# A change to a kernel

A Trainium2 kernel in Tile for eight cores. Each change is traced through the code before it is run; then its result is given, and at the end why.

## The inputs

From the reference program:

~~~python
D_MODEL = 1024
BATCH = 1
SEQ = 256
DEPTH = 2
CHUNK = 64
PLE_DIM = 256
EPS = 1e-6
N_EVEN = (DEPTH + 1) // 2
N_ODD = DEPTH // 2
MIX_WIDTH = D_MODEL
A_HEADS = 8
A_HEAD_DIM = MIX_WIDTH // 2 // A_HEADS
A_WIDTH = A_HEADS * A_HEAD_DIM
GMLP_BLOCK = 128
B_WIDTH = MIX_WIDTH - A_WIDTH
CONV_W = 3
AB_IN = 2 * A_WIDTH + 3 * B_WIDTH
C_HEAD_DIM = 128
C_HEADS = D_MODEL // C_HEAD_DIM
C_WIDTH = C_HEADS * C_HEAD_DIM
D_FF = ((8 * D_MODEL // 3 + 127) // 128) * 128
N_EXPERTS = 8
TOP_K = 2
E_FF = 7 * D_MODEL // 2
kernel_name = "hybrid_gmlp_shortconv_hgrn2_moe_trunk"
_drawn_inputs = setup_float32
def setup_float32(seed: int = 0) -> dict:
    key = jax.random.key(0)
    ks = iter(jax.random.split(key, 32))
    f32 = jnp.float32
    def nrm(shape, scale):
        return jax.random.normal(next(ks), shape, f32) * scale
    return {
        "x": nrm((BATCH, SEQ, D_MODEL), 1.0),
        "p": nrm((DEPTH, BATCH, SEQ, PLE_DIM), 1.0),
        "norm_g": 1.0 + nrm((DEPTH, 4, D_MODEL), 0.1),
        "w_in_ab": nrm((N_EVEN, D_MODEL, AB_IN), D_MODEL ** -0.5),
        "a_ln_g": 1.0 + nrm((N_EVEN, A_WIDTH), 0.1),
        "a_ln_b": nrm((N_EVEN, A_WIDTH), 0.1),
        "a_ws": nrm((N_EVEN, A_HEADS, GMLP_BLOCK, GMLP_BLOCK), GMLP_BLOCK ** -0.5),
        "a_bs": 1.0 + nrm((N_EVEN, A_HEADS, GMLP_BLOCK), 0.1),
        "b_conv": nrm((N_EVEN, CONV_W, B_WIDTH), CONV_W ** -0.5),
        "w_out_ab": nrm((N_EVEN, MIX_WIDTH, D_MODEL), MIX_WIDTH ** -0.5),
        "ffn_w_gu": nrm((N_EVEN, D_MODEL, 2 * D_FF), D_MODEL ** -0.5),
        "ffn_w_down": nrm((N_EVEN, D_FF, D_MODEL), D_FF ** -0.5),
        "w_in_c": nrm((N_ODD, D_MODEL, 4 * C_WIDTH), D_MODEL ** -0.5),
        "lb_param": nrm((DEPTH, C_WIDTH), 0.5),
        "c_onorm_g": 1.0 + nrm((N_ODD, C_WIDTH), 0.1),
        "w_out_c": nrm((N_ODD, C_WIDTH, D_MODEL), C_WIDTH ** -0.5),
        "w_router": nrm((N_ODD, D_MODEL, N_EXPERTS), D_MODEL ** -0.5),
        "b_router": nrm((N_ODD, N_EXPERTS), 0.01),
        "e_w_gu": nrm((N_ODD, N_EXPERTS, D_MODEL, 2 * E_FF), D_MODEL ** -0.5),
        "e_w_down": nrm((N_ODD, N_EXPERTS, E_FF, D_MODEL), E_FF ** -0.5),
        "ple_w_proj": nrm((DEPTH, PLE_DIM, D_MODEL), PLE_DIM ** -0.5),
        "ple_w_gate": nrm((DEPTH, D_MODEL, D_MODEL), D_MODEL ** -0.5),
    }
def setup_float32(seed=0):
    import zlib
    import numpy as np
    out = dict(_drawn_inputs(seed))
    spreads = {}
    factors = {}
    for name, (base, spread) in spreads.items():
        noise = np.random.default_rng([zlib.crc32(name.encode()), seed]).standard_normal(out[name].shape)
        drawn = base * np.exp(spread * noise) if base else spread * noise
        out[name] = __import__('jax').numpy.asarray(drawn.astype(out[name].dtype))
    for name, factor in factors.items():
        out[name] = (out[name] * factor).astype(out[name].dtype)
    return out
def setup_inputs():
    return {k: jnp.asarray(v).astype(jnp.bfloat16) for k, v in setup_float32(0).items()}
~~~

## The kernel

This version passes the check below.

~~~python
import numpy as np
import ml_dtypes
from concourse import mybir
import concourse.bass as bass
BF = mybir.dt.bfloat16
F16 = mybir.dt.float16
F32 = mybir.dt.float32
ACT = mybir.ActivationFunctionType
ALU = mybir.AluOpType
EPS = 1e-6
SC = 1.0 / 32.0
CAP = 96
GROUPS = [list(range(8))]
LEVELS = [64, 32, 16, 8, 4, 2, 1]
def input_shard_spec():
    c8 = ("core_a", "core_b", "hbm")
    return {
        "e_w_gu": (None, c8, None, None),
        "e_w_down": (None, c8, None, None),
        "ffn_w_down": (None, c8, None),
    }
def _consts():
    ar = np.arange(128)
    cols = {}
    cols["ident"] = np.eye(128)
    cols["s1"] = (ar[:, None] == ar[None, :] - 1) * 1.0
    cols["s2"] = (ar[:, None] == ar[None, :] - 2) * 1.0
    cols["x1"] = (ar[:, None] == ar[None, :] + 127) * 1.0
    cols["x2"] = (ar[:, None] == ar[None, :] + 126) * 1.0
    m32 = np.arange(32)
    for b in range(2):
        cols[f"f{b}"] = ((ar[:, None] % 16 == m32[None, :] % 16) & (m32[None, :] // 16 == b)) * 1.0
    cols["tri"] = (ar[:, None] <= ar[None, :]) * 1.0
    cols["ones"] = np.ones((128, 128))
    cols["iota"] = np.tile(np.arange(256), (128, 1)) * 1.0
    ms = []
    for h in LEVELS:
        same = (ar[:, None] // (2 * h)) == (ar[None, :] // (2 * h))
        ms.append(same & ((ar[:, None] // h) % 2 == 0) & ((ar[None, :] // h) % 2 == 1))
    ms.append(ar[:, None] == ar[None, :])
    cols["mask"] = np.concatenate([m * 1.0 for m in ms], 1)
    off, o = {}, 0
    for k, v in cols.items():
        off[k] = (o, o + v.shape[1])
        o += v.shape[1]
    arr = np.concatenate(list(cols.values()), 1).astype(ml_dtypes.bfloat16)
    blk = ((ar[:, None] % 32) == (ar[None, :] % 32)).astype(np.float32)
    return arr, off, blk
def kernel(tc, ins, outs):
    nc = tc.nc
    pid = nc.sync.partition_id()
    out = outs[0]
    carr, coff, cblk = _consts()
    cten = nc.inline_tensor(carr, "consts_bf")
    bten = nc.inline_tensor(cblk, "consts_blk")
    V, S, T, G = nc.vector, nc.scalar, nc.tensor, nc.gpsimd
    from contextlib import ExitStack
    with ExitStack() as es:
        P = es.enter_context(tc.sbuf_pool(name="main", bufs=1))
        W = es.enter_context(tc.sbuf_pool(name="wts", bufs=1))
        PS = es.enter_context(tc.psum_pool(name="ps", bufs=8))
        def ps(shape, dt=F32, name="ps"):
            return PS.tile(shape, dt, name=name, tag="ps")
        cur = [P]
        def sb(shape, dt=F32, name=None, tag=None, bufs=1):
            return cur[0].tile(shape, dt, name=name, tag=tag or name, bufs=bufs)
        def sbm(shape, dt=F32, name=None, tag=None, bufs=1):
            return P.tile(shape, dt, name=name, tag=tag or name, bufs=bufs)
        phase = ExitStack()
        def next_phase(name):
            phase.close()
            cur[0] = phase.enter_context(tc.sbuf_pool(name=name, bufs=1, reuse_waits="tile"))
        def w16(name, shape):
            return W.tile(shape, BF, name=name, tag="w16", bufs=7)
        gate = [None]
        def ld(out, in_, eng=None):
            d = (eng or nc.sync).dma_start(out=out, in_=in_)
            if gate[0] is not None:
                tc.add_manual_dep(d.ins, gate[0].ins.name, mybir.DependencyInfo(mybir.DependencyClass.Sync, mybir.DependencyReason.DATA),
                                  reason="pace weight loads behind the exchange")
            return d
        next_phase("ph0")
        x_tok = sb([128, 2, 1024], BF, "x_tok")
        for b in range(2):
            ld(x_tok[:, b, :], ins["x"][0, b * 128:(b + 1) * 128, :])
        cst = sbm([128, carr.shape[1]], BF, "cst")
        csplit = coff["tri"][0]
        ld(cst[:, 0:csplit], cten[:, 0:csplit])
        ng_rows = sb([64, 128], BF, "ng_rows")
        ld(ng_rows[:], ins["norm_g"].rearrange("l i (k c) -> (l i k) c", c=128))
        w_ingu = w16("w_ingu", [128, 8, 1024])
        w_in, w_gu = w_ingu[:, :, 0:320], w_ingu[:, :, 320:1024]
        wab = ins["w_in_ab"][0].rearrange("(k p) n -> p k n", p=128)
        for j in range(5):
            ld(w_in[:, :, j * 64:(j + 1) * 64], wab[:, :, bass.ds(pid * 64 + j * 512, 64)])
        ws = sb([128, 128], BF, "ws")
        ld(ws[:], ins["a_ws"][0, bass.ds(pid, 1), :, :].rearrange("a i j -> (a i) j"))
        bs_b = sb([128, 1], BF, "bs_b")
        ld(bs_b[:], ins["a_bs"][0, bass.ds(pid, 1), :].rearrange("a (i o) -> (a i) o", o=1))
        lnr = sb([128, 5, 64], BF, "lnr")
        ld(lnr[:, 0, :], ins["a_ln_g"][0, bass.ds(pid * 64, 64)].partition_broadcast(128))
        ld(lnr[:, 1, :], ins["a_ln_b"][0, bass.ds(pid * 64, 64)].partition_broadcast(128))
        ld(lnr[:, 2:5, :], ins["b_conv"][0, :, bass.ds(pid * 64, 64)].partition_broadcast(128))
        ptok = sb([32, 2, 256], BF, "ptok")
        ld(ptok[:], ins["p"][:, 0, bass.ds(pid * 32, 32), :].rearrange("l m c -> m l c"))
        w_o = sb([128, 1024], BF, "w_o")
        ld(w_o[0:64], ins["w_out_ab"][0, bass.ds(pid * 64, 64)])
        ld(w_o[64:128], ins["w_out_ab"][0, bass.ds(pid * 64 + 512, 64)])
        proj = w16("proj", [128, 2, 2, 1024])
        ld(proj[:], ins["ple_w_proj"].rearrange("l (k p) n -> p l k n", p=128))
        blk = sbm([128, 128], F32, "blk")
        ld(blk[:], bten[:, :])
        fgu = ins["ffn_w_gu"][0].rearrange("(k p) n -> p k n", p=128)
        ld(w_gu[:, :, 0:352], fgu[:, :, bass.ds(pid * 352, 352)])
        gsp = sbm([128, 8, 256], BF, "gsp")
        for q in range(4):
            ld(gsp[q * 32:(q + 1) * 32], ins["norm_g"].rearrange("l i (q c) -> q (l i) c", q=4)[q].partition_broadcast(32))
        xs = sb([128, 256], BF, "xs")
        for q in range(4):
            ld(xs[q * 32:(q + 1) * 32, :], ins["x"][0, bass.ds(pid * 32, 32), q * 256:(q + 1) * 256])
        ld(w_gu[:, :, 352:704], fgu[:, :, bass.ds(pid * 352 + 2816, 352)])
        def C(k):
            a, b = coff[k]
            return cst[:, a:b]
        idh = sbm([128, 128], F16, "idh")
        V.tensor_copy(idh[:], C("ident"))
        w_dnc = w16("w_dnc", [128, 7168])
        w_dn = w_dnc[:, 0:3072].rearrange("p (k n) -> p k n", k=3)
        w_c = w_dnc[:, 3072:7168].rearrange("p (k j n) -> p k j n", k=8, j=4)
        w_pg0 = w16("w_pg0", [128, 8, 1024])
        w_pg1 = sbm([128, 8, 1024], BF, "w_pg1")
        w_oc = sbm([128, 1024], BF, "w_oc")
        lbt = sbm([128, 2], BF, "lbt")
        ong = sbm([128, 128], BF, "ong")
        w_r = sbm([128, 8, 8], BF, "w_r")
        b_r = sbm([32, 8], BF, "b_r")
        egu = ins["e_w_gu"][0, 0].rearrange("(k p) n -> p k n", p=128)
        edn = ins["e_w_down"][0, 0].rearrange("(f p) n -> p f n", p=128)
        egt, edt = {}, {}
        def load_egu(g, us=(0, 1)):
            if g not in egt:
                egt[g] = w16(f"egu{g}", [128, 8, 2, 512])
            for u in us:
                for hk in range(2):
                    ld(egt[g][:, hk * 4:hk * 4 + 4, u, :], egu[:, hk * 4:hk * 4 + 4, u * 3584 + g * 512:u * 3584 + (g + 1) * 512])
        def load_edn(g):
            n = 8 if g < 3 else 4
            edt[g] = w16(f"edn{g}", [128, n, 1024])
            for a in range(0, n, 4):
                ld(edt[g][:, a:a + 4, :], edn[:, g * 8 + a:g * 8 + a + 4, :])
        def loads_dn():
            ld(w_dn[:, 0:2, :], ins["ffn_w_down"][0, 0:256].rearrange("(k p) n -> p k n", p=128))
            ld(w_dn[0:96, 2, :], ins["ffn_w_down"][0, 256:352])
            ld(cst[:, csplit:], cten[:, csplit:])
        def loads_pg(w, l):
            for a in (0, 4):
                ld(w[:, a:a + 4], ins["ple_w_gate"][l].rearrange("(k p) n -> p k n", p=128)[:, a:a + 4])
        def loads_c():
            wcv = ins["w_in_c"][0].rearrange("(k p) n -> p k n", p=128)
            for j in range(4):
                ld(w_c[:, :, j, :], wcv[:, :, bass.ds(pid * 128 + j * 1024, 128)])
            ld(lbt[:], ins["lb_param"][:, bass.ds(pid * 128, 128)].rearrange("l c -> c l"))
            ld(ong[:], ins["c_onorm_g"][0, bass.ds(pid * 128, 128)].partition_broadcast(128))
            ld(w_oc[:], ins["w_out_c"][0, bass.ds(pid * 128, 128), :])
            ld(w_r[:], ins["w_router"][0].rearrange("(k p) e -> p k e", p=128))
            ld(b_r[:], ins["b_router"][0].partition_broadcast(32))
        rfm = sbm([128, 2, 1024], F16, "rfm")
        hg1 = sbm([128, 8, 8, 32], F16, "hg1")
        rf0 = rfm
        hg2 = hg1
        rfn = rfm
        hg3 = sbm([128, 8, 256], F16, "hg3")
        gts = sbm([128, 2], F32, "gts")
        rf1 = rf0
        fin = sbm([128, 8, 256], BF, "fin")
        cc = es.enter_context(tc.collective(
            replica_groups=GROUPS, sems=13,
            shared_outs=[t[:] for t in (rfm, hg1, hg3, gts, fin)]))
        nsem = [0]
        def xchg(dst, src, **kw):
            i = nsem[0]
            nsem[0] += 1
            inc = cc.remote_dma_broadcast_einops(dst, src, remote_sem=cc.sems[i], **kw)
            cc.wait_inc(cc.sems[i], inc, acquire=[dst])
        cnt = [0]
        def nm(s):
            cnt[0] += 1
            return f"{s}_{cnt[0]}"
        mhalf = sbm([128, 2], F32, "mhalf")
        V.memset(mhalf[:], -0.5)
        def rsq(o, i, eps=EPS):
            V.tensor_scalar(out=o, in0=i, scalar1=eps, scalar2=None, op0=ALU.add)
            G.tensor_tensor(out=o, in0=o, in1=mhalf[:, 0:o.shape[1]], op=ALU.pow)
        def sp_rstd(src, e=0):
            junk = sb([128, 256], BF, nm("junk"), "junk", 2)
            ss = sb([128, 1], F32, nm("ss"), "ss", 2)
            S.activation(out=junk[:], in_=src, func=ACT.Square, scale=1.0 / 32.0, accum_out=ss[:])
            pt = ps([128, 1])
            T.matmul(pt[:], lhsT=blk[:], rhs=ss[:], start=True, stop=True)
            r = sb([128, 1], F32, nm("rstd"), "rstd", 3)
            rsq(r[:], pt[:], EPS * (SC * SC if e else 1.0))
            return r
        lastT = [None]
        def sp_transpose(src):
            pt = ps([128, 2, 128], F16)
            for j in range(2):
                T.transpose(pt[:, j, :], src[:, j * 128:(j + 1) * 128], idh[:])
            o = sb([128, 256], F16, nm("spT"), "spT", 3)
            lastT[0] = V.tensor_copy(o[:], pt[:].rearrange("p a b -> p (a b)"))
            return o
        def sp_matmul(lhs_of_k, nk, w):
            pt = ps([128, 256])
            for k in range(nk):
                for q in range(4):
                    T.matmul(pt[q * 32:(q + 1) * 32, :], lhsT=lhs_of_k(k), rhs=w[:, k, q * 256:(q + 1) * 256],
                             start=(k == 0), stop=(k == nk - 1), tile_position=(0, 32 * q))
            return pt
        def add_normed(y_ps, base, gidx, name, half=False):
            t = sb([128, 256], F32, nm("t"), "tnorm", 2)
            r = sp_rstd(y_ps[:], 1)
            V.tensor_tensor(out=t[:], in0=y_ps[:], in1=gsp[:, gidx, :], op=ALU.mult)
            hb = None
            if half:
                hb = sb([128, 256], F16, nm("xb"), "hn", 2)
                V.scalar_tensor_tensor(out=hb[:], in0=t[:], scalar=r[:], in1=base, op0=ALU.mult, op1=ALU.add)
            o = sbm([128, 256], F32, name)
            V.scalar_tensor_tensor(out=o[:], in0=t[:], scalar=r[:], in1=base, op0=ALU.mult, op1=ALU.add)
            return (o, hb) if half else o
        def normed(xv_, gidx):
            t = sb([128, 256], F32, nm("t"), "tnorm", 2)
            r = sp_rstd(xv_)
            V.tensor_tensor(out=t[:], in0=xv_, in1=gsp[:, gidx, :], op=ALU.mult)
            o = sb([128, 256], F16, nm("hn"), "hn", 2)
            V.tensor_scalar(out=o[:], in0=t[:], scalar1=r[:], scalar2=None, op0=ALU.mult)
            return o
        def fold(rf):
            pt = ps([128, 256])
            for b in range(2):
                for q in range(4):
                    T.matmul(pt[q * 32:(q + 1) * 32, :], lhsT=C(f"f{b}"), rhs=rf[:, b, q * 256:(q + 1) * 256],
                             start=(b == 0), stop=(b == 1), tile_position=(0, 32 * q))
            return pt
        def ple(x2, xb, l, wg, name):
            xT = sp_transpose(xb)
            xTv = xT[:].rearrange("c (j q m) -> c j q m", j=2, q=4)
            gp = sp_matmul(lambda k: xTv[:, k % 2, k // 2, :], 8, wg)
            th = sb([128, 256], F32, nm("th"), "th", 2)
            S.activation(out=th[:], in_=gp[:], func=ACT.Tanh, scale=0.5)
            t = sb([128, 256], F32, nm("t"), "tnorm", 2)
            V.scalar_tensor_tensor(out=t[:], in0=th[:], scalar=1.0, in1=pph[l][:], op0=ALU.add, op1=ALU.mult)
            o = sbm([128, 256], F32, name)
            V.tensor_tensor(out=o[:], in0=t[:], in1=x2[:], op=ALU.add)
            return o
        pt = ps([128, 64], BF)
        T.transpose(pt[:], ng_rows[:], C("ident")[0:64, 0:64])
        ngT = sb([128, 8], F32, "ngT")
        V.tensor_copy(ngT[:], pt[:, 0:8])
        ss0 = sb([128, 2], F32, "ss0")
        junk0 = sb([128, 1024], BF, "junk0")
        for b in range(2):
            S.activation(out=junk0[:], in_=x_tok[:, b, :], func=ACT.Square, scale=1.0 / 32.0, accum_out=ss0[:, b:b + 1])
        rs0 = sb([128, 2], F32, "rs0")
        rsq(rs0[:], ss0[:])
        xn = sb([128, 2, 1024], F16, "xn")
        V.tensor_scalar(out=xn[:, 0, :], in0=x_tok[:, 0, :], scalar1=rs0[:, 0:1], scalar2=None, op0=ALU.mult)
        S.activation(out=xn[:, 1, :], in_=x_tok[:, 1, :], func=ACT.Copy, scale=rs0[:, 1:2])
        xgT = sb([128, 8, 256], F16, "xgT")
        for half in range(2):
            pt = ps([128, 4, 256], F16)
            for k4 in range(4):
                k = half * 4 + k4
                for b in range(2):
                    T.transpose(pt[:, k4, b * 128:(b + 1) * 128], xn[:, b, k * 128:(k + 1) * 128], idh[:])
            V.tensor_tensor(out=xgT[:, half * 4:half * 4 + 4, :], in0=pt[:],
                            in1=ngT[:, half * 4:half * 4 + 4].unsqueeze(2).to_broadcast([128, 4, 256]), op=ALU.mult)
        pt = ps([128, 128], BF)
        T.transpose(pt[:], ws[:], C("ident"))
        wsT = sb([128, 128], F16, "wsT")
        V.tensor_scalar(out=wsT[:], in0=pt[:], scalar1=SC, scalar2=None, op0=ALU.mult)
        V.memset(wsT[64:128, 0:64], 0.0)
        bs_c = sb([128, 1], F32, "bs_c")
        V.tensor_scalar(out=bs_c[:], in0=bs_b[:], scalar1=SC, scalar2=None, op0=ALU.mult)
        cw = sb([128, 3, 64], F32, "cw")
        V.tensor_scalar(out=cw[:], in0=lnr[:, 2:5, :], scalar1=SC, scalar2=None, op0=ALU.mult)
        uv = sb([128, 2, 128], F32, "uv")
        y0 = sb([128, 2, 128], F16, "y0")
        xbs = sb([128, 2, 64], F32, "xbs")
        sconv = sb([128, 2, 64], F32, "sconv")
        zs = []
        for b in range(2):
            z = ps([128, 320])
            for k in range(8):
                T.matmul(z[:], lhsT=xgT[:, k, b * 128:(b + 1) * 128], rhs=w_in[:, k, :], start=(k == 0), stop=(k == 7))
            zs.append(z)
            S.activation(out=uv[:, b, :], in_=z[:, 0:128], func=ACT.Gelu_apprx_tanh)
            S.copy(xbs[:, b, :], z[:, 128:192])
            V.tensor_tensor(out=sconv[:, b, :], in0=z[:, 192:256], in1=xbs[:, b, :], op=ALU.mult)
        pc = sb([128, 3, 2, 64], F16, "pc")
        for k in range(3):
            V.tensor_tensor(out=pc[:, k], in0=sconv[:], in1=cw[:, k, :].unsqueeze(1).to_broadcast([128, 2, 64]), op=ALU.mult)
        cv = ps([128, 2, 64])
        T.matmul(cv[:], lhsT=C("ident"), rhs=pc[:, 2], start=True, stop=False)
        T.matmul(cv[:], lhsT=C("s1"), rhs=pc[:, 1], start=False, stop=False)
        T.matmul(cv[:], lhsT=C("s2"), rhs=pc[:, 0], start=False, stop=False)
        T.matmul(cv[:, 1, :], lhsT=C("x1"), rhs=pc[:, 1, 0, :], start=False, stop=False)
        T.matmul(cv[:, 1, :], lhsT=C("x2"), rhs=pc[:, 0, 0, :], start=False, stop=True)
        cvs = sb([128, 2, 64], F32, "cvs")
        S.copy(cvs[:], cv[:])
        vn = sb([128, 2, 64], F32, "vn")
        vst = sb([128, 2, 6], F32, "vst")
        vmv = sb([128, 2, 2], F32, "vmv")
        for b in range(2):
            V.bn_stats(out=vst[:, b, :], in_=uv[:, b, 64:128])
            V.bn_aggr(out=vmv[:, b, :], in_=vst[:, b, :])
        vrs = sb([128, 2], F32, "vrs")
        rsq(vrs[:], vmv[:, :, 1])
        for b in range(2):
            V.tensor_scalar(out=vn[:, b, :], in0=uv[:, b, 64:128], scalar1=vmv[:, b, 0:1], scalar2=vrs[:, b:b + 1],
                            op0=ALU.subtract, op1=ALU.mult)
        vn2 = sb([128, 2, 64], F32, "vn2")
        V.tensor_tensor(out=vn2[:], in0=vn[:], in1=lnr[:, 0, :].unsqueeze(1).to_broadcast([128, 2, 64]), op=ALU.mult)
        vnb = sb([128, 2, 64], F16, "vnb")
        V.tensor_tensor(out=vnb[:], in0=vn2[:], in1=lnr[:, 1, :].unsqueeze(1).to_broadcast([128, 2, 64]), op=ALU.add)
        fp = ps([128, 2, 64])
        T.matmul(fp[:], lhsT=wsT[:], rhs=vnb[:], start=True, stop=True)
        V.scalar_tensor_tensor(out=y0[:, :, 0:64], in0=fp[:], scalar=bs_c[:], in1=uv[:, :, 0:64], op0=ALU.add, op1=ALU.mult)
        for b in range(2):
            V.tensor_tensor(out=y0[:, b, 64:128], in0=zs[b][:, 256:320], in1=cvs[:, b, :], op=ALU.mult)
        def reduce_scatter(pss, dst):
            part = sb([128, 2, 1024], F16, nm("part"), "part", 1)
            for b in range(2):
                V.tensor_copy(part[:, b, 0:512], pss[b][0][:])
                gate[0] = S.copy(part[:, b, 512:1024], pss[b][1][:])
                xchg(dst[:, b], part[:, b], rearrange="R (S p) n -> S (R p) n", sizes=dict(p=16))
        def mix_out(y, w, dst):
            pt = ps([128, 2, 128], F16)
            for b in range(2):
                T.transpose(pt[:, b, :], y[:, b, :], idh[:])
            yT = sb([128, 2, 128], F16, nm("yT"), "yT", 2)
            V.tensor_copy(yT[:].rearrange("c b (s p) -> c s b p", s=8), pt[:].rearrange("c a (s b p) -> c (a s) b p", b=2, p=16))
            pss = []
            for b in range(2):
                row = []
                for hh in range(2):
                    pt = ps([128, 512])
                    T.matmul(pt[:], lhsT=yT[:, b, :], rhs=w[:, hh * 512:(hh + 1) * 512], start=True, stop=True)
                    row.append(pt)
                pss.append(row)
            reduce_scatter(pss, dst)
        mix_out(y0, w_o, rfm)
        loads_dn()
        loads_pg(w_pg0, 0)
        pph = []
        for l in range(2):
            pt = ps([128, 2, 32], BF)
            for j in range(2):
                T.transpose(pt[:, j, :], ptok[:, l, j * 128:(j + 1) * 128], C("ident")[0:32, 0:32])
            pT = sb([128, 2, 32], BF, nm("pT"), "pT", 2)
            V.tensor_copy(pT[:], pt[:])
            pp = sp_matmul(lambda k: pT[:, k, :], 2, proj[:, l])
            h = sbm([128, 256], F32, nm("pph"))
            S.activation(out=h[:], in_=pp[:], func=ACT.Copy, scale=0.5)
            pph.append(h)
        x1 = add_normed(fold(rfm), xs[:], 1, "x1")
        hn = normed(x1[:], 2)
        hT = sp_transpose(hn)
        gate[0] = lastT[0]
        xchg(hg1[:], hT[:].rearrange("c (k m) -> c k m", k=8), repeat="R c k m -> S c k R m")
        loads_c()
        def mov(hg, k):
            return hg[:, (k % 2) * 4 + k // 2].rearrange("c r m -> c (r m)")
        hf = sb([128, 3, 256], F16, "hf")
        for mt in range(3):
            n = 128 if mt < 2 else 96
            gp = ps([128, 2, 256])
            for u in range(2):
                for k in range(8):
                    T.matmul(gp[:n, u, :], lhsT=w_gu[:, k, u * 352 + mt * 128:u * 352 + mt * 128 + n], rhs=mov(hg1, k),
                             start=(k == 0), stop=(k == 7))
            sl = sb([128, 256], F32, nm("sl"), "sl", 2)
            S.activation(out=sl[:n], in_=gp[:n, 0, :], func=ACT.Silu)
            nat = "c (s b p) -> c b s p"
            for b in range(2):
                V.scalar_tensor_tensor(out=hf[:n, mt, b * 128:(b + 1) * 128].rearrange("c (s p) -> c s p", s=8),
                                       in0=gp[:n, 1, :].rearrange(nat, b=2, s=8)[:, b], scalar=SC,
                                       in1=sl[:n].rearrange(nat, b=2, s=8)[:, b], op0=ALU.mult, op1=ALU.mult)
        pss = []
        for b in range(2):
            row = []
            for hh in range(2):
                pt = ps([128, 512])
                for mt in range(3):
                    n = 128 if mt < 2 else 96
                    T.matmul(pt[:], lhsT=hf[:n, mt, b * 128:(b + 1) * 128], rhs=w_dn[:n, mt, hh * 512:(hh + 1) * 512],
                             start=(mt == 0), stop=(mt == 2))
                row.append(pt)
            pss.append(row)
        reduce_scatter(pss, rf0)
        load_egu(0)
        load_egu(1, (0,))
        x2, x2b = add_normed(fold(rf0), x1[:], 3, "x2", True)
        x3 = ple(x2, x2b, 0, w_pg0, "x3")
        next_phase("ph1")
        hn = normed(x3[:], 4)
        hT = sp_transpose(hn)
        gate[0] = lastT[0]
        load_egu(1, (1,))
        load_egu(2)
        load_egu(3)
        xchg(hg2[:], hT[:].rearrange("c (k m) -> c k m", k=8), repeat="R c k m -> S c k R m")
        lbd = sb([128, 1], F32, "lbd")
        V.tensor_tensor(out=lbd[:], in0=lbt[:, 1:2], in1=lbt[:, 0:1], op=ALU.subtract)
        lb = sb([128, 1], F32, "lb")
        S.activation(out=lb[:], in_=lbd[:], func=ACT.Sigmoid)
        oml = sb([128, 1], F32, "oml")
        V.tensor_scalar(out=oml[:], in0=lb[:], scalar1=-1.0, scalar2=1.0, op0=ALU.mult, op1=ALU.add)
        qf = ps([128, 2, 256])
        for j in (1, 0):
            for k in range(8):
                T.matmul(qf[:, j, :], lhsT=w_c[:, k, j, :], rhs=mov(hg2, k), start=(k == 0), stop=(k == 7))
        sg = sb([128, 256], F32, "sg")
        S.activation(out=sg[:], in_=qf[:, 1, :], func=ACT.Sigmoid)
        fgt = sb([128, 256], F32, "fgt")
        V.tensor_scalar(out=fgt[:], in0=sg[:], scalar1=oml[:], scalar2=lb[:], op0=ALU.mult, op1=ALU.add)
        kk = sb([128, 256], F32, "kk")
        V.tensor_scalar(out=kk[:], in0=fgt[:], scalar1=-1.0, scalar2=1.0, op0=ALU.mult, op1=ALU.add)
        sq = sb([128, 256], F32, "sq")
        S.activation(out=sq[:], in_=qf[:, 0, :], func=ACT.Sigmoid)
        qq = sb([128, 256], F32, "qq")
        V.tensor_tensor(out=qq[:], in0=sq[:], in1=qf[:, 0, :], op=ALU.mult)
        ig = []
        for b in range(2):
            pt = ps([128, 2, 128])
            for k in range(8):
                T.matmul(pt[:], lhsT=mov(hg2, k)[:, b * 128:(b + 1) * 128], rhs=w_c[:, k, 2:4, :], start=(k == 0), stop=(k == 7))
            ig.append(pt)
        ib = sb([128, 2, 128], F16, "ib")
        gs = sb([128, 2, 128], F32, "gs")
        gs2 = sb([128, 2, 128], F32, "gs2")
        for b in range(2):
            S.activation(out=gs[:, b, :], in_=ig[b][:, 1, :], func=ACT.Sigmoid)
            V.tensor_copy(ib[:, b, :], ig[b][:, 0, :])
            V.scalar_tensor_tensor(out=gs2[:, b, :], in0=gs[:, b, :], scalar=SC, in1=ig[b][:, 1, :], op0=ALU.mult, op1=ALU.mult)
        G.tensor_tensor(out=gs2[:], in0=gs2[:], in1=ong[:].unsqueeze(1).to_broadcast([128, 2, 128]), op=ALU.mult)
        fcl = fgt
        V.tensor_scalar(out=fcl[:], in0=fgt[:], scalar1=5.5e-20, scalar2=None, op0=ALU.max)
        lf = sb([128, 256], F32, "lf")
        S.activation(out=lf[:], in_=fcl[:], func=ACT.Ln)
        onef = sb([128, 256], F32, "onef")
        G.memset(onef[:], 1.0)
        bc = sb([128, 256], F32, "bc")
        V.tensor_tensor_scan(out=bc[:], data0=onef[:], data1=lf[:], initial=0.0, op0=ALU.mult, op1=ALU.add)
        allv = [128] + LEVELS
        D = sb([128, 2, 8, 128], F32, "Dd")
        E = D
        QT = sb([128, 9, 256], F16, "QT")
        KT = sb([128, 9, 256], F16, "KT")
        G.memset(QT[:], 0.0)
        G.memset(KT[:], 0.0)
        S.copy(QT[:, 8, :], qq[:])
        S.copy(KT[:, 8, :], kk[:])
        for li, h in enumerate(allv):
            n = 128 // h
            bv = bc[:].rearrange("p (n t h) -> p n t h", t=2, h=h)
            ref = bv[:, :, 0, h - 1:h].to_broadcast([128, n, h])
            d0 = D[:, 0, li, :].rearrange("p (n h) -> p n h", h=h)
            d1 = D[:, 1, li, :].rearrange("p (n h) -> p n h", h=h)
            e = V
            e.tensor_tensor(out=d0, in0=ref, in1=bv[:, :, 0, :], op=ALU.subtract)
            e.tensor_tensor(out=d1, in0=bv[:, :, 1, :], in1=ref, op=ALU.subtract)
            if li % 2 == 1:
                S.activation(out=E[:, :, li - 1:li + 1, :], in_=D[:, :, li - 1:li + 1, :], func=ACT.Exp)
        for li, h in enumerate(allv):
            for t, (src, dst) in enumerate(((kk, KT), (qq, QT))):
                e = V if t == 0 or li % 2 == 0 else G
                e.tensor_tensor(out=dst[:, li, :].rearrange("p (n t h) -> p n t h", t=2, h=h)[:, :, t, :],
                                in0=src[:].rearrange("p (n t h) -> p n t h", t=2, h=h)[:, :, t, :],
                                in1=E[:, t, li, :].rearrange("p (n h) -> p n h", h=h), op=ALU.mult)
        ops_ = ps([128, 2, 128])
        Asb = []
        xa = ps([128, 128])
        T.matmul(xa[:], lhsT=KT[:, 0, 0:128], rhs=QT[:, 0, 128:256], start=True, stop=True)
        xab = sb([128, 128], F16, "xab")
        S.copy(xab[:], xa[:])
        mk = C("mask").rearrange("p (l t) -> p l t", l=8)
        for b in range(2):
            As = sb([128, 8, 128], F16, f"As{b}")
            for half in range(2):
                ap_ = ps([128, 4, 128])
                for l4 in range(4):
                    l = 1 + half * 4 + l4
                    T.matmul(ap_[:, l4, :], lhsT=KT[:, l, b * 128:(b + 1) * 128], rhs=QT[:, l, b * 128:(b + 1) * 128], start=True, stop=True)
                V.tensor_tensor(out=As[:, half * 4:half * 4 + 4, :], in0=ap_[:], in1=mk[:, half * 4:half * 4 + 4, :], op=ALU.mult)
            Asb.append(As)
        for b in range(2):
            if b == 1:
                T.matmul(ops_[:, 1, :], lhsT=xab[:], rhs=ib[:, 0, :], start=True, stop=False)
            for l in range(8):
                T.matmul(ops_[:, b, :], lhsT=Asb[b][:, l, :], rhs=ib[:, b, :], start=(l == 0 and b == 0), stop=(l == 7))
        oss = sb([128, 2], F32, "oss")
        ojunk = sb([128, 128], F32, "ojunk")
        for b in range(2):
            S.activation(out=ojunk[:], in_=ops_[:, b, :], func=ACT.Square, scale=128.0 ** -0.5, accum_out=oss[:, b:b + 1])
        ors = sb([128, 2], F32, "ors")
        rsq(ors[:], oss[:])
        y1 = sb([128, 2, 128], F16, "y1")
        for b in range(2):
            V.scalar_tensor_tensor(out=y1[:, b, :], in0=ops_[:, b, :], scalar=ors[:, b:b + 1], in1=gs2[:, b, :], op0=ALU.mult, op1=ALU.mult)
        mix_out(y1, w_oc, rfn)
        load_egu(4, (0,))
        x4 = add_normed(fold(rfn), x3[:], 5, "x4")
        next_phase("ph2")
        hi = normed(x4[:], 6)
        xchg(hg3[:], hi[:], repeat="R (a p) c -> S (R p) a c", sizes=dict(a=8, p=16))
        hiT = sp_transpose(hi)
        lg = ps([32, 8])
        tv = hiT[:].rearrange("c (j q m) -> c j q m", j=2, q=4)
        for k in range(8):
            T.matmul(lg[:], lhsT=tv[:, k % 2, k // 2, :], rhs=w_r[:, k, :], start=(k == 0), stop=(k == 7))
        lgs = sb([32, 8], F32, "lgs")
        V.tensor_tensor(out=lgs[:], in0=lg[:], in1=b_r[:], op=ALU.add)
        mx = sb([32, 8], F32, "mx")
        V.max(out=mx[:], in_=lgs[:])
        mid = sb([32, 1], F32, "mid")
        V.tensor_scalar(out=mid[:], in0=mx[:, 0:1], scalar1=mx[:, 1:2], scalar2=-0.5, op0=ALU.add, op1=ALU.mult)
        tg = sb([32, 8], F32, "tg")
        S.activation(out=tg[:], in_=lgs[:], func=ACT.Tanh, bias=mid[:])
        sel = sb([32, 8], F32, "sel")
        V.tensor_scalar(out=sel[:], in0=lgs[:], scalar1=mx[:, 1:2], scalar2=0.5, op0=ALU.is_ge, op1=ALU.mult)
        gate8 = sb([32, 8], F32, "gate8")
        gate_i = V.scalar_tensor_tensor(out=gate8[:], in0=tg[:], scalar=1.0, in1=sel[:], op0=ALU.add, op1=ALU.mult)
        gate[0] = None
        xchg(gts[:], gate8[:], rearrange="R (b p) S -> S (R p) b", sizes=dict(b=2, p=16))
        msk = sb([128, 2], BF, "msk")
        V.tensor_scalar(out=msk[:], in0=gts[:], scalar1=0.0, scalar2=None, op0=ALU.is_gt)
        cum = ps([128, 2])
        T.matmul(cum[:], lhsT=C("tri"), rhs=msk[:], start=True, stop=False)
        T.matmul(cum[:, 1:2], lhsT=C("ones"), rhs=msk[:, 0:1], start=False, stop=True)
        slot = sb([128, 2], F32, "slot")
        V.tensor_tensor(out=slot[:], in0=cum[:], in1=msk[:], op=ALU.mult)
        V.tensor_scalar(out=slot[:], in0=slot[:], scalar1=-1.0, scalar2=None, op0=ALU.add)
        selb = sb([128, 2, CAP], F16, "selb")
        selg = sb([128, 2, CAP], F32, "selg")
        for b in range(2):
            V.tensor_scalar(out=selb[:, b, :], in0=C("iota")[:, 0:CAP], scalar1=slot[:, b:b + 1], scalar2=None, op0=ALU.is_equal)
        V.tensor_copy(selg[:], selb[:])
        gsl = ps([CAP, 1])
        for b in range(2):
            T.matmul(gsl[:], lhsT=selg[:, b, :], rhs=gts[:, b:b + 1], start=(b == 0), stop=(b == 1))
        gsls = sb([CAP, 1], F32, "gsls")
        V.tensor_copy(gsls[:], gsl[:])
        pt = ps([CAP, 2, 128], F16)
        for b in range(2):
            T.transpose(pt[:, b, :], selb[:, b, :], idh[:])
        selT = sb([CAP, 2, 128], F16, "selT")
        V.tensor_copy(selT[:], pt[:])
        xe = sb([128, 8, CAP], F16, "xe")
        for half in range(2):
            pt = ps([128, 4, CAP])
            for k4 in range(4):
                k = half * 4 + k4
                q, j = k // 2, k % 2
                for b in range(2):
                    T.matmul(pt[:, k4, :], lhsT=hg3[:, q * 2 + b, j * 128:(j + 1) * 128], rhs=selb[:, b, :], start=(b == 0), stop=(b == 1))
            V.tensor_copy(xe[:, half * 4:half * 4 + 4, :], pt[:])
        gate[0] = gate_i
        load_egu(4, (1,))
        for g in (5, 6):
            load_egu(g)
        for g in range(4):
            load_edn(g)
        loads_pg(w_pg1, 1)
        he = sb([128, 28, CAP], F16, "he")
        for g in range(7):
            wt = egt[g]
            gp = ps([128, 4, CAP])
            up = ps([128, 4, CAP])
            for i in range(4):
                for u, pp in ((0, gp), (1, up)):
                    for k in range(8):
                        T.matmul(pp[:, i, :], lhsT=wt[:, k, u, i * 128:(i + 1) * 128], rhs=xe[:, k, :], start=(k == 0), stop=(k == 7))
            sl = sb([128, 4, CAP], F32, nm("sle"), "sle", 2)
            S.activation(out=sl[:], in_=gp[:], func=ACT.Silu)
            V.scalar_tensor_tensor(out=he[:, g * 4:g * 4 + 4, :], in0=up[:], scalar=SC, in1=sl[:], op0=ALU.mult, op1=ALU.mult)
        yp = [ps([128, 4, CAP]) for _ in range(2)]
        for f in range(28):
            for n in range(8):
                T.matmul(yp[n // 4][:, n % 4, :], lhsT=edt[f // 8][:, f % 8, n * 128:(n + 1) * 128], rhs=he[:, f, :],
                         start=(f == 0 and n % 4 == 0), stop=(f == 27 and n % 4 == 3))
        yT = sb([128, 8, CAP], F16, "yeT")
        V.tensor_copy(yT[:, 0:4, :], yp[0][:])
        S.copy(yT[:, 4:8, :], yp[1][:])
        ye = sb([CAP, 1024], F16, "ye")
        for hh in range(2):
            pt = ps([CAP, 4, 128], F16)
            for n in range(4):
                T.transpose(pt[:, n, :], yT[:, hh * 4 + n, :], idh[:])
            if hh == 0:
                V.tensor_scalar(out=ye[:, 0:512], in0=pt[:].rearrange("s n c -> s (n c)"), scalar1=gsls[:], scalar2=None, op0=ALU.mult)
            else:
                S.activation(out=ye[:, 512:1024], in_=pt[:].rearrange("s n c -> s (n c)"), func=ACT.Copy, scale=gsls[:])
        pss = []
        for b in range(2):
            row = []
            for hh in range(2):
                pt = ps([128, 512])
                T.matmul(pt[:], lhsT=selT[:, b, :], rhs=ye[:, hh * 512:(hh + 1) * 512], start=True, stop=True)
                row.append(pt)
            pss.append(row)
        reduce_scatter(pss, rf1)
        x5, x5b = add_normed(fold(rf1), x4[:], 7, "x5", True)
        x6 = ple(x5, x5b, 1, w_pg1, "x6")
        x6b = sb([128, 256], BF, "x6b")
        V.tensor_copy(x6b[:], x6[:])
        xchg(fin[:], x6b[:], repeat="R (a p) c -> S (R p) a c", sizes=dict(a=8, p=16))
        fv = fin[:].rearrange("p (q b) c -> p q b c", q=4)
        ov = out[0].rearrange("(s b p) (q c) -> b s p q c", b=2, q=4, s=8)
        for b in range(2):
            (nc.sync, nc.scalar)[b].dma_start(out=ov[b], in_=fv[:, :, b, :])
        phase.close()
~~~

## The check

Each version is built for the chip and then run in the instruction-level simulator with its race detector on. The run must end, and the outputs must be finite and agree with the reference within bounds. A version can fail by a data race, a semaphore race, a deadlock, NaN or inf, wrong values, a read of memory that it has not written, or a refusal by the build. The simulator fills memory that was never written with NaN and refuses most reads of bytes that still belong to an earlier tile. Tile gives a tile its slot at its first write; tiles of one tag take their slots in the order in which the code first writes them, while other ready work may be reordered; a deadlock over slots is found when the kernel is built.

## Change 1, to the kernel above

~~~diff
--- before.py
+++ after.py
@@ -11,7 +11,8 @@
 SC = 1.0 / 32.0
 CAP = 96
 GROUPS = [list(range(8))]
-LEVELS = [64, 32, 16, 8, 4, 2, 1]
+LEVELS = [1, 2, 4, 8, 16, 32, 64, 128]
+MASKED = [1, 2, 4, 8]
 def input_shard_spec():
     c8 = ("core_a", "core_b", "hbm")
     return {
@@ -34,10 +35,10 @@
     cols["ones"] = np.ones((128, 128))
     cols["iota"] = np.tile(np.arange(256), (128, 1)) * 1.0
     ms = []
-    for h in LEVELS:
+    for h in MASKED:
         same = (ar[:, None] // (2 * h)) == (ar[None, :] // (2 * h))
         ms.append(same & ((ar[:, None] // h) % 2 == 0) & ((ar[None, :] // h) % 2 == 1))
-    ms.append(ar[:, None] == ar[None, :])
+    ms.insert(0, ar[:, None] == ar[None, :])
     cols["mask"] = np.concatenate([m * 1.0 for m in ms], 1)
     off, o = {}, 0
     for k, v in cols.items():
@@ -422,12 +423,20 @@
         S.activation(out=sg[:], in_=qf[:, 1, :], func=ACT.Sigmoid)
         fgt = sb([128, 256], F32, "fgt")
         V.tensor_scalar(out=fgt[:], in0=sg[:], scalar1=oml[:], scalar2=lb[:], op0=ALU.mult, op1=ALU.add)
-        kk = sb([128, 256], F32, "kk")
-        V.tensor_scalar(out=kk[:], in0=fgt[:], scalar1=-1.0, scalar2=1.0, op0=ALU.mult, op1=ALU.add)
+        QK = sb([128, 2, 256], F32, "QK")
+        QKT = sb([128, 9, 2, 256], F16, "QKT")
+        G.memset(QKT[:], 0.0)
+        S.activation(out=QK[:, 1, :], in_=fgt[:], func=ACT.Identity, scale=-1.0, bias=1.0)
+        tot = {1: fgt}
+        for h in LEVELS[1:-1]:
+            tot[h] = sb([128, 256 // h], F32, f"tot{h}")
+            pv = tot[h // 2][:].rearrange("p (n t) -> p n t", t=2)
+            V.tensor_tensor(out=tot[h][:], in0=pv[:, :, 0], in1=pv[:, :, 1], op=ALU.mult)
         sq = sb([128, 256], F32, "sq")
         S.activation(out=sq[:], in_=qf[:, 0, :], func=ACT.Sigmoid)
         qq = sb([128, 256], F32, "qq")
         V.tensor_tensor(out=qq[:], in0=sq[:], in1=qf[:, 0, :], op=ALU.mult)
+        V.tensor_tensor(out=QK[:, 0, :], in0=qq[:], in1=fgt[:], op=ALU.mult)
         ig = []
         for b in range(2):
             pt = ps([128, 2, 128])
@@ -439,64 +448,66 @@
         gs2 = sb([128, 2, 128], F32, "gs2")
         for b in range(2):
             S.activation(out=gs[:, b, :], in_=ig[b][:, 1, :], func=ACT.Sigmoid)
-            V.tensor_copy(ib[:, b, :], ig[b][:, 0, :])
+            S.copy(ib[:, b, :], ig[b][:, 0, :])
+        def seg(a, h):
+            return bass.AP(a.tensor, a.offset + h, [a.ap[0], [256 - h, 2], [2 * h, 128 // h], [1, h]])
+        def segtot(h):
+            a = tot[h][:]
+            return bass.AP(a.tensor, a.offset, [a.ap[0], [1, 2], [2, 128 // h], [0, h]])
+        S.copy(QKT[:, 0, 0, :], qq[:])
+        S.copy(QKT[:, 0, 1, :], QK[:, 1, :])
+        mk = C("mask").rearrange("p (l t) -> p l t", l=5)
+        sc4 = [ps([128, 4, 128]) for _ in range(2)]
+        sc8 = ps([128, 2, 128])
+        big = ps([128, 2, 128])
+        ops_ = ps([128, 2, 128])
+        As = sb([128, 2, 4, 128], F16, "As")
+        As8 = sb([128, 2, 128], F16, "As8")
+        Ab = sb([128, 2, 128], F16, "Ab")
+        xab = sb([128, 128], F16, "xab")
+        def score(o, l, b, lo=0, n=128, p0=0, p1=128, **kw):
+            c = b * 128 + lo
+            T.matmul(o, lhsT=QKT[p0:p1, l, 1, c:c + n], rhs=QKT[p0:p1, l, 0, c:c + n], **kw)
+        for b in range(2):
+            score(sc4[b][:, 0, :], 0, b, start=True, stop=True)
+        for li, h in enumerate(LEVELS):
+            V.tensor_copy(seg(QKT[:, li + 1], h), seg(QK[:], h))
+            if h < 128:
+                V.tensor_tensor(out=seg(QK[:], h), in0=seg(QK[:], h), in1=segtot(h), op=ALU.mult)
+            if h <= 4:
+                for b in range(2):
+                    score(sc4[b][:, li + 1, :], li + 1, b, start=True, stop=True)
+            elif h == 8:
+                for b in range(2):
+                    score(sc8[:, b, :], li + 1, b, start=True, stop=True)
+            elif h == 16:
+                for b in range(2):
+                    V.tensor_tensor(out=As[:, b], in0=sc4[b][:], in1=mk[:, 0:4, :], op=ALU.mult)
+            elif h == 64:
+                V.tensor_tensor(out=As8[:], in0=sc8[:], in1=mk[:, 4:5, :].to_broadcast([128, 2, 128]), op=ALU.mult)
+                for b in range(2):
+                    score(big[:, b, :], li + 1, b, p0=0, p1=64, start=(b == 0), stop=False)
+                    for i in range(2):
+                        score(big[i * 64:i * 64 + 64, b, i * 64:i * 64 + 64], li, b, i * 64, 64, start=False, stop=False,
+                              tile_position=(0, 64 * i))
+                    for i in range(4):
+                        score(big[i * 32:i * 32 + 32, b, i * 32:i * 32 + 32], li - 1, b, i * 32, 32, start=False, stop=False,
+                              tile_position=(0, 32 * i))
+                    score(big[:, b, :], li + 1, b, p0=64, p1=128, start=False, stop=(b == 1))
+                S.copy(Ab[:], big[:])
+        for b in range(2):
+            for l in range(4):
+                T.matmul(ops_[:, b, :], lhsT=As[:, b, l, :], rhs=ib[:, b, :], start=(l == 0 and b == 0), stop=False)
+        xa = ps([128, 128])
+        T.matmul(xa[:], lhsT=QKT[:, 8, 1, 0:128], rhs=QKT[:, 8, 0, 128:256], start=True, stop=True)
+        S.copy(xab[:], xa[:])
+        for b in range(2):
+            T.matmul(ops_[:, b, :], lhsT=As8[:, b, :], rhs=ib[:, b, :], start=False, stop=False)
+            T.matmul(ops_[:, b, :], lhsT=Ab[:, b, :], rhs=ib[:, b, :], start=False, stop=False)
+        T.matmul(ops_[:, 1, :], lhsT=xab[:], rhs=ib[:, 0, :], start=False, stop=True)
+        for b in range(2):
             V.scalar_tensor_tensor(out=gs2[:, b, :], in0=gs[:, b, :], scalar=SC, in1=ig[b][:, 1, :], op0=ALU.mult, op1=ALU.mult)
         G.tensor_tensor(out=gs2[:], in0=gs2[:], in1=ong[:].unsqueeze(1).to_broadcast([128, 2, 128]), op=ALU.mult)
-        fcl = fgt
-        V.tensor_scalar(out=fcl[:], in0=fgt[:], scalar1=5.5e-20, scalar2=None, op0=ALU.max)
-        lf = sb([128, 256], F32, "lf")
-        S.activation(out=lf[:], in_=fcl[:], func=ACT.Ln)
-        onef = sb([128, 256], F32, "onef")
-        G.memset(onef[:], 1.0)
-        bc = sb([128, 256], F32, "bc")
-        V.tensor_tensor_scan(out=bc[:], data0=onef[:], data1=lf[:], initial=0.0, op0=ALU.mult, op1=ALU.add)
-        allv = [128] + LEVELS
-        D = sb([128, 2, 8, 128], F32, "Dd")
-        E = D
-        QT = sb([128, 9, 256], F16, "QT")
-        KT = sb([128, 9, 256], F16, "KT")
-        G.memset(QT[:], 0.0)
-        G.memset(KT[:], 0.0)
-        S.copy(QT[:, 8, :], qq[:])
-        S.copy(KT[:, 8, :], kk[:])
-        for li, h in enumerate(allv):
-            n = 128 // h
-            bv = bc[:].rearrange("p (n t h) -> p n t h", t=2, h=h)
-            ref = bv[:, :, 0, h - 1:h].to_broadcast([128, n, h])
-            d0 = D[:, 0, li, :].rearrange("p (n h) -> p n h", h=h)
-            d1 = D[:, 1, li, :].rearrange("p (n h) -> p n h", h=h)
-            e = V
-            e.tensor_tensor(out=d0, in0=ref, in1=bv[:, :, 0, :], op=ALU.subtract)
-            e.tensor_tensor(out=d1, in0=bv[:, :, 1, :], in1=ref, op=ALU.subtract)
-            if li % 2 == 1:
-                S.activation(out=E[:, :, li - 1:li + 1, :], in_=D[:, :, li - 1:li + 1, :], func=ACT.Exp)
-        for li, h in enumerate(allv):
-            for t, (src, dst) in enumerate(((kk, KT), (qq, QT))):
-                e = V if t == 0 or li % 2 == 0 else G
-                e.tensor_tensor(out=dst[:, li, :].rearrange("p (n t h) -> p n t h", t=2, h=h)[:, :, t, :],
-                                in0=src[:].rearrange("p (n t h) -> p n t h", t=2, h=h)[:, :, t, :],
-                                in1=E[:, t, li, :].rearrange("p (n h) -> p n h", h=h), op=ALU.mult)
-        ops_ = ps([128, 2, 128])
-        Asb = []
-        xa = ps([128, 128])
-        T.matmul(xa[:], lhsT=KT[:, 0, 0:128], rhs=QT[:, 0, 128:256], start=True, stop=True)
-        xab = sb([128, 128], F16, "xab")
-        S.copy(xab[:], xa[:])
-        mk = C("mask").rearrange("p (l t) -> p l t", l=8)
-        for b in range(2):
-            As = sb([128, 8, 128], F16, f"As{b}")
-            for half in range(2):
-                ap_ = ps([128, 4, 128])
-                for l4 in range(4):
-                    l = 1 + half * 4 + l4
-                    T.matmul(ap_[:, l4, :], lhsT=KT[:, l, b * 128:(b + 1) * 128], rhs=QT[:, l, b * 128:(b + 1) * 128], start=True, stop=True)
-                V.tensor_tensor(out=As[:, half * 4:half * 4 + 4, :], in0=ap_[:], in1=mk[:, half * 4:half * 4 + 4, :], op=ALU.mult)
-            Asb.append(As)
-        for b in range(2):
-            if b == 1:
-                T.matmul(ops_[:, 1, :], lhsT=xab[:], rhs=ib[:, 0, :], start=True, stop=False)
-            for l in range(8):
-                T.matmul(ops_[:, b, :], lhsT=Asb[b][:, l, :], rhs=ib[:, b, :], start=(l == 0 and b == 0), stop=(l == 7))
         oss = sb([128, 2], F32, "oss")
         ojunk = sb([128, 128], F32, "ojunk")
         for b in range(2):
~~~

### Trace

1. Hunks in the diff's order.
   - `LEVELS` becomes ascending, 1 to 128; `MASKED` is 1, 2, 4, 8.
   - `_consts`: the mask holds five 128-column blocks, the diagonal first.
   - `kk` becomes `QK[:, 1, :]`; `QK`, `QKT` and `tot` are new; a G memset covers `QKT`.
   - `QK[:, 0, :]` holds `qq * fgt`.
   - `ib` is copied by S.
   - `seg` and `segtot` build access patterns by hand. PSUM tiles `sc4` (two), `sc8`, `big`, `ops_` and `xa` use tag `ps`.
   - The level loop replaces the log, scan and exp block. `big` sums three levels, its top level in two 64-row halves.
   - The `ops_` chain is rebuilt, and the `gs2` product moves behind it.

2. Mask indices. `ms.insert(0, ...)` gives diagonal, 1, 2, 4, 8, and `l=5` matches 640 columns. `sc4[b][:, li + 1]` receives h=1, 2, 4 at 1, 2, 3, with the diagonal at 0; `mk[:, 0:4]` aligns. `mk[:, 4:5]` is h=8, which `sc8` holds. Consistent, and `cst` is sized from `carr`.

3. Does `seg` stay in its row? Steps are `[256 - h, 2], [2 * h, 128 // h], [1, h]` from offset h.
   - h=1: q at 1, 3, ..., 255; k at 256, 258, ..., 510.
   - h=16: q begins at 16 and ends at 255; k begins at 256 and ends at 495.
   - h=128: q is 128..255 and k is 256..383.
   All lie inside 512 elements, and dim 0 remains the partition step. This is q in odd blocks and k in even blocks.

4. Does `segtot` pick the right totals? `tot[h]` has 256/h entries. q reads 0, 2, 4, ... (the preceding even block); k reads 1, 3, 5, ... (the following odd block). At h=64 there are four entries and the largest index is 3. `LEVELS[1:-1]` creates 2 to 64, `tot[1]` is `fgt`, and h=128 skips the multiply. Every total is written before its read.

5. Is the recurrence right? Initially q carries f_i and k carries 1-f_j. Each level first copies into `QKT[:, li + 1]`, then extends q by the even block's total and k by the odd block's. A pair (j, i) therefore receives the product from j+1 to i. Blocks left untouched keep the same start or end in the doubled block. The removed log clamp guarded `Ln`, which no longer exists; products that underflow become zero. The values agree.

6. Unwritten halves of `QKT`: `G.memset(QKT[:], 0.0)` precedes all the copies, and Tile orders overlapping writes. `QKT[:, 0]` is written whole by two S copies, the second from `QK[:, 1, :]` before its in-place update. No unwritten read.

7. PSUM slots. The order of first writes is `qf`, `ig` twice, `sc4` twice, `sc8`, `big`, `ops_`, `xa`: nine tiles for eight slots. `qf` is last read by `qq`, which depends on none of the later tiles, so `xa` has a slot. `ig` stays until the late `gs2`, yet later tiles such as the one in `mix_out` need results behind it anyway. No cycle. SBUF: `QKT` takes 9216 bytes, as much as `QT` and `KT` together, while the 8192-byte `Dd` goes. No squeeze.

8. `ops_` accumulation. One start, at b=0, l=0, clears the bank's bits. The first b=1 matmul finds its columns clear and overwrites. Later matmuls add, and `xab` enters last. The single `stop` changes nothing in hardware, by the Trainium skill's page on PSUM. Sound.

9. `big` values. At h=64, `li` is 6, so levels 7, 6, 5 are h=64, 32, 16. With one pair per 128 tokens h=64 needs no mask. The 64-wide and 32-wide diagonal squares isolate h=32 and h=16. The first b=0 matmul covers all four quadrants with `start=True`; the diagonal squares add onto set bits. The two halves `p0=0, p1=64` and `p0=64, p1=128` sum the full contraction of 128. Numerically sound if the writes are ordered.

10. Are those writes ordered? The PE stream is:
    - b=0: rows 0..63 into `big[:, 0, :]`; two 64-column tiles and four 32-column tiles, each over all 128 rows; then rows 64..127 into `big[:, 0, :]`.
    - b=1: rows 0..63 into `big[:, 1, :]`, directly after.
    `big` is [128, 2, 128] fp32, 1024 bytes, so both b halves share one bank. The half matmuls have K=64 and M=128: row tiles at rows 0 and 64 of one tiling shape. Their outputs span partitions 0..127, hence the same four quadrants. The columns differ (0..127 against 128..255), but the skill's PSUM page makes the collision one of bank and quadrant, not of address.

11. Does something separate that pair? The last b=0 matmul and the first b=1 matmul are adjacent on TensorE, with only a weight load between them. The Trainium skill's TensorE page says a weight load for a non-conflicting row group can be pulled ahead, and matmuls on distinct row groups run concurrently, starting about 4 ns apart. Finishing in program order does not keep the two streams from writing the bank in the same cycle. Both instructions are TensorE matmuls, so Tile supplies queue order and no wait; two TensorE writes from different row tiles into one bank are exactly what that order does not cover. The skill's PSUM page gives the result as a collision error, or silently wrong sums for very narrow outputs; here each matmul has 128 columns.

12. Other matmuls for the same hazard: `sp_matmul`, `fold` and the diagonal squares use column tiles over the same row start 0, on disjoint partitions. `sc4`, `sc8`, `xa` and `ops_` contract all 128 rows. Only `big` mixes row tiles in a bank.

13. Remaining operands. `S.activation(... func=ACT.Identity, scale=-1.0, bias=1.0)` uses immediates, which ACTIVATE accepts. Each V product reads at most one PSUM tensor, and G touches SBUF only. The values, slots and space hold. The forecast is a PSUM bank conflict in `big`, between the row-64 half of b=0 and the row-0 half of b=1, which nothing orders; the uncertainty is whether the detector models row-tile concurrency.

Verdict before the run: it fails with a data race (chance of passing: 14 in 100).

### Result

The version failed with a data race.

~~~text
concourse.bass_interp.WorkerRaceCondition: Worker process crashed during simulation: 1 (exit code 1), 2 (exit code 1), 3 (exit code 1), 4 (exit code 1), 5 (exit code 1), 6 (exit code 1), 7 (exit code 1), 8 (exit code 1)
Worker 1 raised bass_rust.PsumBankConflict: PSUM bank conflict (core 0): PE WRITE(ps_660) and the earlier PE WRITE(ps_660) both use PSUM bank 0, partitions 0-31, and nothing orders them: the earlier instruction is PE instruction #450 and engine PE is only synchronized with PE instructions through #448. PSUM collision: two Tensor Engine matmuls from different row tiles (stationary operands at SBUF partitions 0 and 64, tiling mode 64x128) write the same PSUM bank quadrant (partitions 0-127 and 0-127) without ordering. The PE array runs different row tiles of one tiling mode concurrently; on trn2 [cut]
Prior Instruction I-693 :  PE Matmult out=[dt.float32@ps_660_set:[[256, 128], [1, 128]]] in=[dt.float16@QKT_610_set+3584:[[4608, 64], [1, 128]], dt.float16@QKT_610_set+3840:[[4608, 64], [1, 128]]] start_tensor_calc=True stop_tensor_calc=False tile_size=(64, 128) tile_position=(0, 0) ldweights=False  layer=timed_kernel
Current Instruction I-700 :  PE Matmult out=[dt.float32@ps_660_set:[[256, 128], [1, 128]]] in=[dt.float16@QKT_610_set+298496:[[4608, 64], [1, 128]], dt.float16@QKT_610_set+298752:[[4608, 64], [1, 128]]] start_tensor_calc=False stop_tensor_calc=False tile_size=(64, 128) tile_position=(64, 0) ldweights=False  layer=timed_kernel
Prior Instruction Traceback:
File "kernel.py", line 489, in kernel
score(big[:, b, :], li + 1, b, p0=0, p1=64, start=(b == 0), stop=False)
File "kernel.py", line 470, in score
T.matmul(o, lhsT=QKT[p0:p1, l, 1, c:c + n], rhs=QKT[p0:p1, l, 0, c:c + n], **kw)
~~~

## Trying a fix

Steps 10 to 12 found the mixed row tiles in `big`, `ps_660`. The reported pair is both halves of b=0, not step 11's: I-693 reads QKT+3584 (7·512), I-700 +298496 (64·4608+3584). The diagonal squares between order nothing. A repair must use one row tile per bank: contract all 128 rows.

~~~diff
--- before.py
+++ after.py
@@ -487,12 +487,11 @@
                 V.tensor_tensor(out=As8[:], in0=sc8[:], in1=mk[:, 4:5, :].to_broadcast([128, 2, 128]), op=ALU.mult)
                 for b in range(2):
-                    score(big[:, b, :], li + 1, b, p0=0, p1=64, start=(b == 0), stop=False)
+                    score(big[:, b, :], li + 1, b, start=(b == 0), stop=False)
                     for i in range(2):
                         score(big[i * 64:i * 64 + 64, b, i * 64:i * 64 + 64], li, b, i * 64, 64, start=False, stop=False,
                               tile_position=(0, 64 * i))
                     for i in range(4):
-                        score(big[i * 32:i * 32 + 32, b, i * 32:i * 32 + 32], li - 1, b, i * 32, 32, start=False, stop=False,
+                        score(big[i * 32:i * 32 + 32, b, i * 32:i * 32 + 32], li - 1, b, i * 32, 32, start=False, stop=(b == 1),
                               tile_position=(0, 32 * i))
-                    score(big[:, b, :], li + 1, b, p0=64, p1=128, start=False, stop=(b == 1))
                 S.copy(Ab[:], big[:])
         for b in range(2):
~~~

Every matmul into `big` now contracts 128 rows from row 0, so no second row tile exists for either b. The full matmul still starts the bank and covers four quadrants; the squares add to it, and the last four carry the stop, one per quadrant. No tile is added and the sum keeps its terms. The remaining risk is a fault beyond the crash, such as wrong values or a race in the reordered chain, which the trace does not suggest. Chance of passing: 88 in 100.

The patched version passed the check.

The run confirms that one row tile removes the conflict and that the sums agree; the patched version was not run on a chip. The patch cures the fault and gives up only the split of the top level's contraction. "A repair must use one row tile per bank" is too strong: separate PSUM tiles for the two row tiles, summed afterwards, or a wait wherever the writes pass from one row tile to the other, would also do. No other printed place slices a contraction off row 0.

## Why change 1 failed

The deciding rule is in the Trainium skill's PSUM page: different row tiles of one tiling mode may not write one bank and quadrant without ordering. Queue order on PE, which is all that Tile gives, does not supply it. Before the change, the printed matmuls and transposes took their operands from partition 0, so there was no second row tile to order.

A chip can be harmed: the b=0 upper half and the b=1 lower half are adjacent, and the PSUM page measured error 1004 at four or more columns. The run stopped before it reached that pair. The try's "The diagonal squares between order nothing" holds for the detector; the run does not show whether the six squares separate the reported pair on a chip.

The trace in hindsight. Steps 10 and 11 decided it: row tiles 0 and 64 write the same four quadrants of `big`, and PE queue order does not order them. Step 13 forecasts a pair that the run never reached: "between the row-64 half of b=0 and the row-0 half of b=1". Step 10 listed the sequence that holds the reported pair, but step 11 tested the adjacent one alone. The result settles step 13's doubt about "whether the detector models row-tile concurrency": it does. The patched version keeps the recurrence of step 5 and passes. Among the squares, step 12's "on disjoint partitions" holds only for those of one size and one `b`: the 32-wide squares write inside the 64-wide ones, which is no row-tile hazard because both contract all 128 rows.

To carry over. When matmuls contract over different row tiles, here those at partitions 0 and 64, check whether two of them write one PSUM bank quadrant, including pairs with full-row matmuls between them, because Tile gives two TensorE writes only queue order.
